# A change to a kernel

A Trainium2 kernel in raw Bass. Each change is traced through the code before it is run; then its result is given, and at the end why.

## The inputs

From the reference program:

~~~python
D_MODEL = 1024
BATCH = 1
SEQ = 256
DEPTH = 1
N_META = 16
CHUNK = 128
PAD_FRONT = CHUNK - N_META
D_MIX = D_MODEL
RET_HEADS = 4
RET_DK = D_MIX // 2 // RET_HEADS
RET_DV = D_MIX // 2 // RET_HEADS
MLSTM_HEADS = 4
MLSTM_DH = D_MIX // 2 // MLSTM_HEADS
CONV_K = 5
N_EXPERTS = 16
EC_CAPACITY = 2
D_FF = 128 * ((8 * D_MODEL // 3 + 127) // 128)
ROPE_BASE = 10000.0
EPS = 1e-6
NEG = -1e30
RET_QK = RET_HEADS * RET_DK
RET_V = RET_HEADS * RET_DV
ML_W = MLSTM_HEADS * MLSTM_DH
N_GATES = 4 * MLSTM_HEADS
PROJ_SIZES = (RET_QK, RET_QK, RET_V, RET_V, ML_W, ML_W, ML_W, ML_W, N_GATES)
PROJ_COLS = sum(PROJ_SIZES)
SPLIT_AT = tuple(int(s) for s in np.cumsum(PROJ_SIZES)[:-1])
DEPTH_2 = 2
N_EVEN = (DEPTH_2 + 1) // 2
N_ODD = DEPTH_2 // 2
NEG_INF = -1e30
Q_BLOCK = 128
FOX_WIDTH = D_MODEL // 2
FOX_HEAD_DIM = 64
FOX_HEADS = FOX_WIDTH // FOX_HEAD_DIM
SC_WIDTH = D_MODEL - FOX_WIDTH
SC_GROUPS = SC_WIDTH // 64
SC_K = 3
LRU_WIDTH = D_MODEL
LRU_BW = 256
RG_CONV_K = 4
def setup_inputs(seed=0):
    out = dict(first_inputs(seed))
    for name, value in second_inputs(seed + 1).items():
        if name != "x":
            out[name + "_2"] = value
    return out
def setup_inputs(seed=0):
    import zlib
    import numpy as np
    out = dict(_drawn_inputs(seed))
    spreads = {}
    factors = {'conv_b': 4.062,
     'g_mix_post_2': 2.719,
     'g_cross_pre_2': 3.533,
     'g_cross_post_2': 3.046,
     'g_ffn_pre_2': 2.792,
     'g_ffn_post_2': 4.259,
     'c_conv_b_2': 4.679,
     'c_b_a_2': 60.135,
     'c_b_i_2': 23.503}
    for name, (base, spread) in spreads.items():
        noise = np.random.default_rng([zlib.crc32(name.encode()), seed]).standard_normal(out[name].shape)
        drawn = base * np.exp(spread * noise) if base else spread * noise
        out[name] = jnp.asarray(drawn.astype(out[name].dtype))
    for name, factor in factors.items():
        out[name] = (out[name] * factor).astype(out[name].dtype)
    return out
~~~

## The kernel

This version passes the check below. Parts that the changes do not touch are left out, as marked.

~~~python
from contextlib import ExitStack
import numpy as np
import concourse.bass as bass
from concourse import mybir
P = 128
F32 = mybir.dt.float32
F32R = mybir.dt.float32r
U32 = mybir.dt.uint32
ALU = mybir.AluOpType
ACT = mybir.ActivationFunctionType
AX = mybir.AxisListType
D = 1024
# ... lines 13 to 16 left out
TT = (T + P - 1) // P
ROWS = [min(P, T - P * i) for i in range(TT)]
H = 4
EXP = 16
# ... lines 21 to 52 left out
def constants():
# ... lines 54 to 56 left out
    c["ident"] = np.eye(P, dtype=f)
# ... lines 58 to 62 left out
    half = 64
    inv = 10000.0 ** (-np.arange(half, dtype=f) / half)
# ... lines 65 to 91 left out
def build(nc, t, out, upto=99):
    with ExitStack() as ctx:
# ... lines 94 to 99 left out
        def S(name):
            if name not in sems:
                sems[name] = ctx.enter_context(nc.semaphore(name))
            return sems[name]
        bank = [ctx.enter_context(nc.psum_tensor(f"bank{i}", [P, 512], F32)) for i in range(8)]
        W = sb("weight_ring", SLOTS * SLOT)
        ident = sb("ident", P)
# ... lines 107 to 128 left out
        def tiles(ap, n):
            return ap.rearrange("p (t n) -> p t n", t=n)
# ... lines 131 to 181 left out
        aff = z(TT * EXP, 24896)
# ... lines 183 to 248 left out
                self.last[bank_no] = (taker, self.taken[taker])
                return len(self.entries) - 1
        pj = Projections()
        A_FIRST = [pj.add(k % 2, "act") for k in range(32)]
        A_OUT = [pj.add(k % 4, "dve") for k in range(8)]
        if True:
            C = {}
            for L in range(2):
                if L == 0:
                    for k in range(12):
                        C["ab", k] = pj.add(k % 4, "act")
                    for k in range(4):
                        C["mix_out", 0, k] = pj.add(k % 4, "act")
                else:
                    for k in range(5):
                        C["c_in", k] = pj.add(k % 4, "act")
                    for k in range(8):
                        C["c_gates", k] = pj.add(k % 4, "act")
                    for k in range(5, 8):
                        C["c_in", k] = pj.add(k % 4, "act")
                    for k in range(4):
                        C["mix_out", 1, k] = pj.add(k % 4, "act")
                for k in range(4):
                    C["xq", L, k] = pj.add(k % 4, "act")
                for k in range(4):
                    C["xo", L, k] = pj.add(k % 4, "act")
                for k in range(FT // 2):
                    C["gate", L, k] = pj.add((2 * k) % 4, "dve")
                    C["up", L, k] = pj.add((2 * k + 1) % 4, "dve")
                for k in range(4):
                    C["down", L, k] = pj.add(k, "act")
        chunk_used = []
        for name, c in C_CHUNKS:
            L = int(name[-1]) if name[-1].isdigit() else None
            if name == "ab":
                entry = C["ab", c]
            elif name in ("ab_out", "c_out"):
                entry = C["mix_out", 0 if name == "ab_out" else 1, c]
            elif name == "c_in":
                entry = C["c_in", (c + 4) % 8]
            elif name in ("c_a", "c_i"):
                entry = C["c_gates", 3 if name == "c_a" else 7]
            elif name[:-1] == "down" and c < FT // 2 - 1:
                chunk_used.append((S("ffn_down_used"), L * (FT // 2 - 1) + c + 1))
                continue
            elif name[:-1] == "down":
                entry = C["down", L, 3]
            else:
                entry = C[name[:-1], L, c]
            chunk_used.append((S("proj_ready"), entry + 1))
        c_index = {key: k for k, key in enumerate(C_CHUNKS)}
        def is_split(k):
            name, c = C_CHUNKS[k]
            if name == "c_in":
                return c in (5, 6, 7, 0)
            return {"ab": 1 <= c <= 5, "ab_out": True, "c_out": True, "xq": c > 0, "xo": True, "gate": c > 0,
                    "up": True, "down": True}.get(name.rstrip("01"), False)
        split_chunks = [k for k in range(len(C_CHUNKS)) if is_split(k)]
        split_index = {k: n for n, k in enumerate(split_chunks)}
        POOL_TILES = 5
        def raw_slot(k):
            return W[:, (k % CSLOTS) * SLOT:(k % CSLOTS + 1) * SLOT]
        highs = rounded("weights_high_ring", "weight_ring", CSLOTS * SLOT, PSLOTS * SLOT)
        lows = rounded("weights_low_ring", "weight_ring", (CSLOTS + PSLOTS) * SLOT, PSLOTS * SLOT)
        x_high = rounded("input_high", "weight_ring", (CSLOTS + 2 * PSLOTS) * SLOT, SLOT)
        x_low_ffn = rounded("input_low_ffn", "squares", 0, SLOT)
        x_low_pre = rounded("input_low_pre", "arena", 12288, SLOT)
        x_low_out = rounded("input_low_out", "arena", 14336, SLOT)
        def part(ring, n):
            return ring[:, (n % PSLOTS) * SLOT:(n % PSLOTS + 1) * SLOT]
        def chunk_landed(eng, key):
            k = c_index[key]
            s = k % CSLOTS
            eng.wait_ge(landed(s), 16 * (A_USES[s] + B_USES[s] + k // CSLOTS + 1))
            return s
        def taken_after(who, k):
            return sum(1 for e in pj.entries[:k + 1] if e[1] == who)
        def pe_bank_free(pe, k):
            before = pj.entries[k][2]
            if before:
# ... lines 329 to 334 stand in the diff
        def _(sp):
            x, meta = t["x"][0], t["meta_tokens"]
            xt = tiles(xtok, TT)
            sp.dma_start(xt[0:META, 0, :], meta).then_inc(S("x_landed"), 16)
            sp.dma_start(xt[META:P, 0, :], x[0:P - META, :]).then_inc(S("x_landed"), 16)
            sp.dma_start(xt[:, 1, :], x[P - META:2 * P - META, :]).then_inc(S("x_landed"), 16)
            sp.dma_start(xt[0:META, 2, :], x[2 * P - META:SEQ, :]).then_inc(S("x_landed"), 16)
            w_in = t["w_in"][0].rearrange("(t p) n -> p t n", p=P)
            w_out = t["w_out"][0].rearrange("(t p) n -> p t n", p=P)
            sp.dma_start(tiles(GW[:], KT), w_in[:, :, 4096:4112]).then_inc(S("gate_w_landed"), 16)
            for tile, group in enumerate(VEC_ROWS):
                for name, n in group:
                    at = VEC_AT[name][1]
                    src = t[name]
                    flat = src.rearrange(" ".join("abc"[:len(src.shape)]) + " -> (" + " ".join("abc"[:len(src.shape)]) + ")") \
                        if len(src.shape) > 1 else src
                    sp.dma_start(vrow[at:at + n, tile * P:(tile + 1) * P],
                                   flat.rearrange("(r f) -> r f", f=P)).then_inc(S("vec_landed"), 16)
            sp.wait_ge(S("vec_landed"), 16 * sum(len(g) for g in VEC_ROWS))
            for k, (name, c) in enumerate(A_CHUNKS):
                if k >= SLOTS:
                    sp.wait_ge(S("proj_ready"), 2 * (k - SLOTS + 1))
                src = w_in if name == "w_in" else w_out
                sp.dma_start(tiles(W[:, (k % SLOTS) * SLOT:(k % SLOTS + 1) * SLOT], KT),
                             src[:, :, 256 * c:256 * c + 256]).then_inc(landed(k % SLOTS), 16)
            sp.dma_start(tiles(RW[:], KT), t["w_router"][0].rearrange("(t p) n -> p t n", p=P))\
              .then_inc(S("router_w_landed"), 16)
            if upto < 2:
                return
            sp.wait_ge(S("gates_ready"), 2)
            sp.dma_start(tiles(GW[:, 0:64], KT), t["ab_w_in_2"][0].rearrange("(t p) n -> p t n", p=P)[:, :, 1536:1544])\
              .then_inc(S("fox_w_landed"), 16)
            def expert_slot(s):
                return W[:, s * DFF:(s + 1) * DFF]
            mem = t["mem_2"][0].rearrange("(i p) n -> p i n", p=P)
            def last_a_use(s):
                lo, hi = s * DFF // SLOT, ((s + 1) * DFF - 1) // SLOT
                return max(max(k for k in range(NA) if k % SLOTS == a) for a in range(lo, min(hi, SLOTS - 1) + 1)) + 1
            def gate_load(e, s):
                src = t["w_gate"][0][bass.ds(e, 1)].rearrange("a (t p) n -> t p (a n)", p=P)
                sp.dma_start(expert_slot(s), src[s]).then_inc(landed(s), 16)
            def up_load(e, s):
                src = t["w_up"][0][bass.ds(e, 1)].rearrange("a (t p) n -> t p (a n)", p=P)
                sp.dma_start(expert_slot(s), src[s]).then_inc(landed(s), 16)
            def down_load(e, s):
                src = t["w_down"][0][bass.ds(e, 1)].rearrange("a (p j) n -> p (a j n)", p=P)
                sp.dma_start(expert_slot(s), src[:, s * DFF:(s + 1) * DFF]).then_inc(landed(s), 16)
            def kv_load(e):
                L, c = e // 8, e % 8
                for half in range(2):
                    src = t["w_xkv_2"].rearrange("l (t p) (h c n) -> p l h c t n", p=P, h=2, n=P)
                    src = src[:, bass.ds(L, 1), half, bass.ds(c, 1)]
                    sp.dma_start(tiles(kvw[:], KT)[:, :, half * P:(half + 1) * P],
                                 src.rearrange("p l c t n -> p (l c t) n")).then_inc(S("kv_landed"), 16)
            def rest_of_expert(e):
                for s in range(ESLOTS):
                    sp.wait_ge(S("gate_used"), 8 * e + s + 1)
                    up_load(e, s)
                for s in range(ESLOTS):
                    sp.wait_ge(S("up_used"), 8 * e + s + 1)
                    down_load(e, s)
            for s in range(ESLOTS):
                sp.wait_ge(S("proj_ready"), 2 * last_a_use(s))
                gate_load(0, s)
            sp.wait_ge(S("proj_ready"), 2 * NA)
            sp.dma_start(tiles(memtok, 2), mem).then_inc(S("mem_landed"), 16)
            kv_load(0)
            rest_of_expert(0)
            with sp.Fori(1, EXP) as e:
                for s in range(ESLOTS):
                    sp.wait_ge(S("down_used"), 8 * e - 8 + s + 1)
                    gate_load(e, s)
                sp.wait_ge(S("kv_used"), e)
                kv_load(e)
                rest_of_expert(e)
            if upto < 3:
                return
            def chunk_source(name, c):
                col = slice(256 * c, 256 * c + 256)
                if name == "ab":
# ... lines 415 to 451 left out
        def _(pool):
# ... lines 453 to 464 left out
            for n in range(H * TT):
# ... lines 466 to 470 left out
                blk = dec[0:ROWS[i], h, i, P * i:P * i + ROWS[i]]
                pool.tensor_tensor(blk, blk, ident[0:ROWS[i], 0:ROWS[i]], ALU.add).then_inc(S("decay_ready"), 1)
# ... lines 473 to 501 left out
        def _(pe):
# ... lines 503 to 531 left out
            for i in range(KT):
                if i >= 4:
                    pe.wait_ge(S("xt_taken_act" if i % 2 == 0 else "xt_taken_dve"), i // 2 - 1)
                for j in range(TT):
                    last = pe.transpose(bank[i % 4][:, P * j:P * j + ROWS[j]], xt[0:ROWS[j], j, P * i:P * i + P],
                                        ident[0:ROWS[j], 0:ROWS[j]])
                last.then_inc(S("xt_ready"), 1)
            pe.wait_ge(S("vec_landed"), 16 * sum(len(g) for g in VEC_ROWS))
            for j, n in enumerate(VEC_COUNT):
                last = pe.transpose(bank[4][:, P * j:P * j + n], vrow[0:n, P * j:P * j + P], ident[0:n, 0:n])
# ... lines 542 to 565 left out
            def values_to_tokens(src, dst_bank):
                s3 = tiles(src, H)
                for j in range(TT):
                    for h in range(H):
                        last = pe.transpose(bank[dst_bank + j][0:ROWS[j], P * h:P * h + P],
                                            s3[:, h, P * j:P * j + ROWS[j]], ident[:])
# ... lines 572 to 588 left out
            for j in range(TT):
                last = pe.transpose(bank[3][0:ROWS[j], 8 * j:8 * j + 8], Bb[0:8, P * j:P * j + ROWS[j]], ident[0:8, 0:8])
# ... lines 591 to 593 left out
            def scores(q, k, gate, sem):
                pe.wait_ge(*gate)
                for j in range(TT):
                    last = pe.matmul(bank[4 + j][0:ROWS[j], 0:T], k[:, P * j:P * j + ROWS[j]], q, start=True, stop=True)
# ... lines 598 to 615 left out
            for n in range(8):
# ... lines 617 to 626 left out
                for j in order:
                    lo, hi = span(d, j)
                    pe.matmul(bank[2][:, lo:hi], mv3[0:ROWS[j], j, P * h:P * h + P], pt[0:ROWS[j], j, lo:hi],
                              start=(j == order[0]), stop=(j == order[-1]))
                for j in order:
                    lo, hi = span(d, j)
                    last = pe.matmul(bank[3][0:8, lo:hi], into[0:ROWS[j], 8 * r:8 * r + 8], pt[0:ROWS[j], j, lo:hi],
# ... lines 634 to 636 left out
                    scores(qk[:, h + 1, :], qk[:, H + h + 1, :], (S("m_probs"), n + 1), "m_scores")
            pe.wait_ge(S("recip_ready"), 1)
            for r in range(8):
                if r >= 2:
                    pe.wait_ge(S("recip_taken"), r - 1)
                else:
                    pe.wait_ge(S("num_taken"), 8)
                pe.matmul(bank[2 + r % 2][:, 0:T], pick[0:8, P * r:P * r + P], rowt[0:8, :], start=True, stop=True)\
                    .then_inc(S("recip_bcast"), 1)
            def head_mean(src, first_bank):
                s3 = tiles(src, H)
                for h in range(H):
                    last = pe.matmul(bank[first_bank + h][:, 0:T], ones[:], s3[:, h, :], start=True, stop=True)
                last.then_inc(S("hn_mean"), 1)
            def head_variance(sq, first_bank, n):
                sq3 = tiles(sq, H)
                pe.wait_ge(S("hn_squares"), n + 1)
                for h in range(H):
                    last = pe.matmul(bank[first_bank + h][:, 0:T], ones[:], sq3[:, h, :], start=True, stop=True)
                last.then_inc(S("hn_var"), 1)
            rq3, rk3, rv3 = tiles(rqT, H), tiles(rkT, H), tiles(rv, TT)
            pe.wait_ge(S("rot_out"), 8)
            pe.wait_ge(S("args_ready"), 8)
            for h in range(H):
                scores(rq3[:, h, :], rk3[:, h, :], (S("m_probs"), 8) if h == 0 else (S("r_probs"), h), "r_scores")
                if h == 0:
                    pe.wait_ge(S("hm_ready"), 1)
                    pe.wait_ge(S("proj_taken_act"), 32)
                    head_mean(HM, 0)
                if h == 2:
                    head_variance(hm_squares, 0, 0)
                pt = tiles(SQ[:, (h % 2) * 816:(h % 2 + 1) * 816], TT)
                pe.wait_ge(S("r_probs"), h + 1)
                if h:
                    pe.wait_ge(S("ret_taken"), h)
                for j in range(TT):
                    last = pe.matmul(bank[7][:, 0:T], rv3[0:ROWS[j], j, P * h:P * h + P], pt[0:ROWS[j], j, :],
                                     start=(j == 0), stop=(j == TT - 1))
                last.then_inc(S("ret_ready"), 1)
            pe.wait_ge(S("ret_taken"), H)
            head_mean(RET, 4)
            def out_part(n, first, end):
                k = 16 + n // 2
                if n % 2 == 0 and first == H:
                    chunk_a(k)
                if first == H:
                    pe_bank_free(pe, A_OUT[n])
                w = tiles(W[:, (k % SLOTS) * SLOT:(k % SLOTS + 1) * SLOT], KT)
                for i in range(first, end):
                    if n == 0 and i < H:
                        pe.wait_ge(S("y_ready"), 2 + i)
                    last = pe.matmul(bank[pj.entries[A_OUT[n]][0]][:, 0:T], w[:, i, P * (n % 2):P * (n % 2) + P], u3[:, i, :],
                                     start=(i == H), stop=(i == H - 1))
                if first == 0:
                    last.then_inc(S("proj_ready"), 1)
            pe.wait_ge(S("y_ready"), 1)
            for n in range(4):
                if n == 2:
                    head_variance(SQ[:, 0:H * T], 4, 1)
                out_part(n, H, KT)
            for n in range(KT):
                if n >= 4:
                    out_part(n, H, KT)
                out_part(n, 0, H)
                if n >= 3 and n % 2 == 1:
                    norm_part((n - 3) // 2, T)
            norm_part(3, T)
            if upto < 2:
                return
            pe.wait_ge(S("router_w_landed"), 16)
            rw = tiles(RW[:], KT)
            u23 = tiles(u2, KT)
            for i in range(KT):
                pe.wait_ge(S("norm_out"), 8 + i + 1)
                last = pe.matmul(bank[4][0:EXP, 0:T], rw[:, i, :], u23[:, i, :], start=(i == 0), stop=(i == KT - 1))
            last.then_inc(S("router_ready"), 1)
            pe.wait_ge(S("logits_taken"), 1)
            for j in range(TT):
                last = pe.transpose(bank[4][0:ROWS[j], 16 * j:16 * j + 16], logitsT[0:EXP, P * j:P * j + ROWS[j]], ident[0:EXP, 0:EXP])
            last.then_inc(S("router_ready"), 1)
# ... lines 717 to 723 stand in the diff
            pe.wait_ge(S("mem_landed"), 16)
            m3 = tiles(memtok, 2)
            for b in range(4):
                pe.wait_ge(S("utok_taken"), b + 1)
                for i in range(2):
                    for j in range(2):
# ... lines 730 to 741 stand in the diff
                last = pe.matmul(bank[5 + b][:, 0:272], ones[0:EXP, :], spread[0:EXP, 272 * b:272 * b + 272], start=True, stop=True)
            pe.transpose(bank[4][:, 0:EXP], idx2[0:EXP], ident[0:EXP, 0:EXP])
            pe.transpose(bank[4][:, EXP:2 * EXP], val2[0:EXP], ident[0:EXP, 0:EXP]).then_inc(S("choice_ready"), 1)
            ut3, ste3 = tiles(utok, TT), tiles(STe, TT)
            xs3 = tiles(xs, KT)
            mw3, kw3 = tiles(mwork, KT), tiles(kvw, KT)
            def gather():
                for i in range(KT):
                    for j in range(TT):
                        last = pe.matmul(bank[6][:, CAP * i:CAP * i + CAP], ut3[0:ROWS[j], j, P * i:P * i + P],
                                         ste3[0:ROWS[j], j, :], start=(j == 0), stop=(j == TT - 1))
                last.then_inc(S("xs_ready"), 1)
            def hidden(e, first_bank, sem, use):
                for s in range(ESLOTS):
                    if use == 2:
                        scatter(e, s)
                    pe.wait_ge(landed(s), 48 * e + 16 * (A_USES[s] + use))
                    w = W[:, s * DFF:(s + 1) * DFF].rearrange("p (f j) -> p f j", j=FT)
                    for c, (lo, hi) in enumerate(HCHUNKS):
                        for half in range(2):
                            last = pe.matmul(bank[first_bank + c][MPAD * half:MPAD * half + MPAD, 0:(hi - lo) * HF],
                                             xs3[:, s, :], w[:, lo:hi, HF * half:HF * half + HF],
                                             start=(s == 0), stop=(s == ESLOTS - 1), skip_group_check=True)
                    last.then_inc(S(sem), 1)
            def scatter(e, i):
                if i == 0:
                    pe.wait_ge(S("y_taken"), e + 1)
                    pe.wait_ge(S("se_ready"), e + 1)
                    pe.wait_ge(S("kv_taken"), e + 1)
                else:
                    pe.wait_ge(S("scatter_taken"), 8 * e + i)
                r, c = MPAD * (i // 4), P * (i % 4)
                pe.matmul(bank[7][:, 0:T], ys[r:r + MPAD, c:c + P], Se[r:r + MPAD, :], start=True, stop=True)\
                    .then_inc(S("scatter_ready"), 1)
            pe.wait_ge(S("xs_pads"), 1)
            pe.wait_ge(S("gather_ready"), TT)
            pe.wait_ge(S("ste_ready"), 1)
            gather()
            hid3 = th.rearrange("p (f j) -> p f j", j=HF)
            with pe.Fori(0, EXP) as e:
                pe.wait_ge(S("xs_taken"), e + 1)
                hidden(e, 0, "gate_used", 1)
                hidden(e, 3, "up_used", 2)
                pe.wait_ge(S("scatter_taken"), 8 * e + 8)
                pe.wait_ge(S("kv_landed"), 32 * e + 32)
                pe.wait_ge(S("mwork_ready"), e + 1)
                for i in range(KT):
                    pe.matmul(bank[7][:, 0:256], kw3[:, i, 0:P], mw3[:, i, :], start=(i == 0), stop=(i == KT - 1))
                for m in range(2):
                    for i in range(KT):
                        last = pe.matmul(bank[7][:, 256 + P * m:256 + P * m + P], mw3[:, i, P * m:P * m + P], kw3[:, i, P:2 * P],
                                         start=(i == 0), stop=(i == KT - 1))
                last.then_inc(S("kv_used"), 1)
                pe.wait_ge(S("ste_ready"), e + 2)
                gather()
                pe.wait_ge(S("hid_ready"), 3 * e + 3)
                for j in range(HF):
                    last = pe.transpose(bank[j // 4][:, P * (j % 4):P * (j % 4) + P], hid3[:, :, j], ident[:])
                    if j % 4 == 3 or j == HF - 1:
                        last.then_inc(S("hidT_ready"), 1)
                pe.wait_ge(S("xs_taken"), e + 2)
                slots = 0
                for j in range(FT):
                    if j < HF and j % 4 == 0:
                        pe.wait_ge(S("hidT_taken"), 3 * e + j // 4 + 1)
                    while slots <= DOWN_SLOT[j]:
                        pe.wait_ge(landed(slots), 48 * e + 16 * (A_USES[slots] + 3))
                        slots += 1
                    at = P * (j % HF) + MPAD * (j // HF)
                    for half in range(2):
                        last = pe.matmul(bank[6][MPAD * half:MPAD * half + MPAD, :], hidT[:, at:at + MPAD],
                                         W[:, j * D + 512 * half:j * D + 512 * half + 512],
                                         start=(j == 0), stop=(j == FT - 1), skip_group_check=True)
                    if j + 1 in DOWN_END:
                        last.then_inc(S("down_used"), 1)
            for i in range(KT):
                scatter(EXP, i)
            if upto < 3:
                return
            pe.wait_ge(S("scatter_taken"), 8 * (EXP + 1))
# ... lines 822 to 827 left out
            def pair(key, entry, moving, fresh=False, halves=(0, 1)):
# ... lines 829 to 831 left out
                for half in halves:
                    last = column_tile(entry, s, P * half, moving, 256, at=256 * half, wait=False, done=False,
                                       fresh=outs[0] - 8 if fresh and half == 0 else None)
# ... lines 835 to 846 left out
            def transpose_probs(n, src):
# ... lines 848 to 850 left out
                for qi in range(2):
                    for m in range(2):
                        last = pe.transpose(bank[7][:, 256 * m + P * qi:256 * m + P * qi + P],
                                            src[:, 256 * qi + P * m:256 * qi + P * m + P], ident[:])
# ... lines 855 to 869 left out
            def pair3(key, entry, x_low):
# ... lines 871 to 873 left out
                for half in range(2):
                    c = slice(P * half, P * half + P)
                    last = three_passes(bank[pj.entries[entry][0]][:, 256 * half:256 * half + 256],
# ... lines 877 to 883 left out
            for L in range(2):
# ... lines 885 to 937 left out
                else:
# ... lines 939 to 944 left out
                    for k in range(8):
# ... lines 946 to 951 left out
                        for half in range(2):
                            for i in range(2):
                                last = pe.matmul(bank[k % 4][:, 256 * half:256 * half + 256], w[:, 2 * b + i, P * half:P * half + P],
# ... lines 955 to 1024 left out
            for n in range(4):
                j, half = n // 2, n % 2
                for i in range(4):
                    last = pe.transpose(bank[n][:, P * i:P * i + P], x3[:, 4 * half + i, P * j:P * j + P], ident[:])
                last.then_inc(S("out_ready"), 1)
        @block.scalar
        def _(act):
# ... lines 1032 to 1057 left out
            act.dma_start(ident[:], t["ident"]).then_inc(S("ident_landed"), 16)
# ... lines 1059 to 1066 left out
            for i in range(0, KT, 2):
                act.wait_ge(S("xt_ready"), i + 1)
                act.activation(ht3[:, i, :], bank[i % 4][:, 0:T], ACT.Copy).then_inc(S("xt_taken_act"), 1)
# ... lines 1070 to 1095 left out
            def take(k, dst, func=ACT.Copy, scale=1.0, src=None):
# ... lines 1097 to 1100 left out
            def values(dst, first, count):
                d3 = tiles(dst, TT)
                for j in range(TT):
                    act.wait_ge(S("values_ready"), count + j + 1)
                    act.activation(d3[0:ROWS[j], j, :], bank[4 + j][0:ROWS[j], :], ACT.Copy).then_inc(S("values_taken"), 1)
            act.wait_ge(S("pads_ready"), 2)
            mv_T, mo_T, rq_T, rk_T, rv_T, rg_T = (tiles(x, H) for x in (mvT, moT, rqT, rkT, rvT, rgT))
            for k in range(12):
                if k < 8:
                    take(k, qkp[:, k, PAD:PAD + T])
                else:
                    take(k, mv_T[:, k - 8, :])
                decay(k)
                if 2 <= k < 10:
                    act.wait_ge(S("conv_ready"), k - 1)
                    act.activation(sq8[:, k - 2, :], qk[:, k - 2, :], ACT.Tanh, scale=0.5).then_inc(S("conv_tanh"), 1)
            act.wait_ge(S("xt_ready"), KT)
            values(mv, 4, 0)
            for k in range(12, 24):
                dst = (rq_T, rk_T, rv_T)[(k - 12) // 4][:, k % 4, :]
                take(k, dst, scale=float(P) ** -0.5 if k < 16 else 1.0)
            values(rv, 4, TT)
            act.wait_ge(S("stab_ready"), 1)
            act.activation(Mr[0:8], Mr[0:8], ACT.Exp, scale=-1.0).then_inc(S("floor_ready"), 1)
            act.wait_ge(S("decay_ready"), H * TT)
            num3 = tiles(NUM, 8)
            def unit_exps(n):
                h, d = n // 2, n % 2
                pt = tiles(SQ[:, (n % 2) * 816:(n % 2 + 1) * 816], TT)
                act.wait_ge(S("args_ready"), n + 1)
                for j in range(TT):
                    lo, hi = (P * j, T) if d == 0 else (0, min(T, P * (j + 1)))
                    last = act.activation(pt[0:ROWS[j], j, lo:hi], pt[0:ROWS[j], j, lo:hi], ACT.Exp, scale=-1.0)
                last.then_inc(S("unit_exps"), 1)
            unit_exps(0)
            for n in range(8):
                h, d = n // 2, n % 2
                if n < 7:
                    unit_exps(n + 1)
                k = 24 + n
                if k < 28:
                    take(k, mo_T[:, k - 24, :], ACT.Tanh, 0.5)
                else:
                    take(k, rg_T[:, k - 28, :])
                act.wait_ge(S("num_ready"), n + 1)
                act.activation(num3[:, 4 * d + h, :], bank[2][:, 0:T], ACT.Copy).then_inc(S("num_taken"), 1)
            act.wait_ge(S("proj_taken_act"), 32)
            act.activation(QK[:, 0:H * T], rgT, ACT.Tanh, scale=0.5).then_inc(S("rg_tanh"), 1)
            log_exp_set()
            def hn_squares(src, sq, n):
                act.wait_ge(S("hn_centred"), n + 1)
                act.activation(sq, src, ACT.Square).then_inc(S("hn_squares"), 1)
            def hn_rstd(dst, first_bank, n):
                act.wait_ge(S("hn_var"), n + 1)
                ln = tiles(dst, H)
                for h in range(H):
                    last = act.activation(ln[:, h, :], bank[first_bank + h][:, 0:T], ACT.Ln, bias=eps, scale=1.0 / P)
                after(last)
                act.activation(dst, dst, ACT.Exp, scale=-0.5).then_inc(S("hn_rstd"), 1)
            ret3 = tiles(RET, H)
            for h in range(H):
                if h == 1:
                    hn_squares(HM, hm_squares, 0)
                if h == 3:
                    hn_rstd(hm_rstd, 0, 0)
                act.wait_ge(S("ret_ready"), h + 1)
                act.activation(ret3[:, h, :], bank[7][:, 0:T], ACT.Copy).then_inc(S("ret_taken"), 1)
            hn_squares(RET, SQ[:, 0:H * T], 1)
            hn_rstd(ret_rstd, 4, 1)
            if upto < 2:
                return
            squares(ht3, T, ("proj_taken_dve", 0))
            rstd(T)
            a3 = tiles(aff, TT)
            act.wait_ge(S("router_max"), 2)
            for j in range(TT):
                last = act.activation(a3[0:ROWS[j], j, :], bank[4][0:ROWS[j], 16 * j:16 * j + 16], ACT.Exp,
                                      bias=smax[0:ROWS[j], j:j + 1], accum_out=ssum[0:ROWS[j], j:j + 1])
                last.then_inc(S("router_exps"), 1)
            ut3 = tiles(utok, TT)
# ... lines 1181 to 1187 stand in the diff
                act.activation(mT[:, 512 * b:512 * b + 512], bank[b][:], ACT.Copy).then_inc(S("mem_taken"), 1)
            act.wait_ge(S("mem_taken"), 4)
            act.wait_ge(S("norm_out"), 16)
            squares(tiles(mT, KT), 256)
            rstd(256)
            act.wait_ge(S("norm_sum"), 3)
            act.memzero(ys).then_inc(S("y_taken"), 1)
            act.memzero(small[0:8, 176:177]).then_inc(S("kv_taken"), 1)
            def take_xs(count):
                act.wait_ge(S("xs_ready"), count)
                act.activation(tiles(xs, KT)[:, :, 0:CAP], tiles(bank[6][:, 0:KT * CAP], KT), ACT.Copy).then_inc(S("xs_taken"), 1)
            take_xs(1)
            with act.Fori(0, EXP) as e:
                act.wait_ge(S("gate_used"), 8 * e + 8)
                for c, (lo, hi) in enumerate(HCHUNKS):
                    act.activation(th[:, HF * lo:HF * hi], bank[c][:, 0:HF * (hi - lo)], ACT.Tanh, scale=0.5)\
                       .then_inc(S("gate_tanh"), 1)
                act.wait_ge(S("kv_used"), e + 1)
                act.activation(kT2[:, bass.ds(256 * e, 256)], bank[7][:, 0:256], ACT.Copy)
                act.activation(v2[:, bass.ds(256 * e, 256)], bank[7][:, 256:512], ACT.Copy).then_inc(S("kv_taken"), 1)
                take_xs(e + 2)
                for b in range(3):
                    act.wait_ge(S("hidT_ready"), 3 * e + b + 1)
                    n = min(4, HF - 4 * b) * P
                    act.activation(hidT[:, 512 * b:512 * b + n], bank[b][:, 0:n], ACT.Copy).then_inc(S("hidT_taken"), 1)
                act.wait_ge(S("down_used"), 8 * e + 8)
                act.activation(ys, bank[6][:], ACT.Copy).then_inc(S("y_taken"), 1)
            if upto < 3:
                return
            x3, hn3, y3 = tiles(xT, KT), tiles(hN, KT), tiles(yT, KT)
            log_exp_set()
            act.wait_ge(S("scatter_ready"), 8 * (EXP + 1))
            squares(ht3[:, :, META:T], 256, ("scatter_taken", 8 * EXP))
            rstd(256)
            outs = [8 * 5]
            def pre_norm():
                squares(x3, 256, ("norm_out", outs[0] - 8))
                rstd(256)
                outs[0] += 8
            def post_norm(entries):
                for n, k in enumerate(entries):
                    proj_ready(act, k)
                    b = bank[pj.entries[k][0]]
                    squares_pair(n, tiles(b[:], 2), 256)
                    act.activation(hN[:, 512 * n:512 * n + 512], b[:], ACT.Copy).then_inc(S("proj_taken_act"), 1)
                rstd(256)
                outs[0] += 8
            def att_softmax(n, buf, scale, from_bank):
                act.wait_ge(S("att_max"), n + 1)
                for qi in range(2):
                    src = (bank[4 + n % 2] if from_bank else buf)[:, 256 * qi:256 * qi + 256]
                    last = act.activation(buf[:, 256 * qi:256 * qi + 256], src, ACT.Exp,
                                          bias=smax[:, 2 * (n % 2) + qi:2 * (n % 2) + qi + 1], scale=scale,
                                          accum_out=ssum[:, 2 * (n % 2) + qi:2 * (n % 2) + qi + 1])
                    last.then_inc(S("att_exps"), 1)
            def take_probs(n, dst):
                act.wait_ge(S("pt_ready"), n + 1)
                act.activation(dst, bank[7][:], ACT.Copy).then_inc(S("pt_taken"), 1)
            for L in range(2):
                pre_norm()
                if L == 0:
                    act.wait_ge(S("magnitudes"), 4)
                    after(act.activation(frow2[0:8], frow2[0:8], ACT.Exp, scale=-1.0))
                    act.activation(frow2[0:8], frow2[0:8], ACT.Ln, bias=1.0).then_inc(S("log_terms"), 1)
                    for k in range(6):
                        dst = (fq, fk, fv)[k // 2]
                        take(C["ab", k], dst[:, 512 * (k % 2):512 * (k % 2) + 512], src=lambda b: b[:])
                    att_softmax(0, fox_e[0], 1.0, False)
                    for n in range(8):
                        if n < 7:
                            att_softmax(n + 1, fox_e[(n + 1) % 2], 1.0, False)
                        take_probs(n, fox_pt[n % 2])
                        if n < 6:
                            dst = (fb, fc, fu)[n // 2]
                            take(C["ab", 6 + n], dst[:, 512 * (n % 2):512 * (n % 2) + 512], src=lambda b: b[:])
                        if n % 2 == 1:
                            act.wait_ge(S("att_out"), n + 1)
                            ins = act.activation(y3[:, n // 2, :], bank[4][:, 0:256], ACT.Copy)
                            ins.then_inc(S("att_out_taken"), 1)
                    act.wait_ge(S("att_out_taken"), 4)
                else:
# ... lines 1269 to 1273 left out
                    def gelu_in(k):
# ... lines 1275 to 1278 left out
                        act.activation(lgate[:, 512 * k:512 * k + 512], b[:], ACT.Copy).then_inc(S("proj_taken_act"), 1)
# ... lines 1280 to 1317 left out
                for n in range(n0, n0 + 4):
# ... lines 1319 to 1322 left out
                    act.activation(xo[:, 512 * (n % 4):512 * (n % 4) + 512], bank[6][:], ACT.Copy).then_inc(S("att_out_taken"), 1)
# ... lines 1324 to 1334 left out
            for n in range(4):
                j, half = n // 2, n % 2
                act.wait_ge(S("out_ready"), n + 1)
                act.activation(tiles(yT, 2)[:, j, 512 * half:512 * half + 512], bank[n][:], ACT.Copy).then_inc(S("out_rows"), 1)
        @block.vector
        def _(dve):
# ... lines 1341 to 1424 left out
            def unit_args(n):
# ... lines 1426 to 1431 left out
                for j in range(TT):
                    if d == 0:
                        lo, hi = P * j, T
                        bar = bar_fwd[0:ROWS[j], 0:T - P * j]
                    else:
                        lo, hi = 0, min(T, P * (j + 1))
                        bar = bar_bwd[0:ROWS[j], 256 - P * j:256 - P * j + hi]
                    last = dve.scalar_tensor_tensor(out=pt[0:ROWS[j], j, lo:hi], in0=bank[7][0:ROWS[j], lo:hi],
                                                    scalar=acol[0:ROWS[j], 8 * j + r:8 * j + r + 1], in1=bar,
                                                    op0=ALU.subtract, op1=ALU.max)
                last.then_inc(S("args_ready"), 1)
            def unit_probs(n):
# ... lines 1444 to 1447 left out
                for j in range(TT):
                    lo, hi = (P * j, T) if d == 0 else (0, min(T, P * (j + 1)))
                    v = pt[0:ROWS[j], j, lo:hi]
                    last = dve.scalar_tensor_tensor(out=v, in0=v, scalar=MLSTM_C, in1=bank[4 + j][0:ROWS[j], lo:hi],
# ... lines 1452 to 1464 left out
            for j in range(TT):
                last = dve.tensor_copy(acol[0:ROWS[j], 8 * j:8 * j + 8], bank[3][0:ROWS[j], 8 * j:8 * j + 8])
# ... lines 1467 to 1506 left out
            for h in range(H):
# ... lines 1508 to 1511 left out
                for j in range(TT):
                    last = dve.tensor_tensor(pt[0:ROWS[j], j, :], dec[0:ROWS[j], h, j, :], bank[4 + j][0:ROWS[j], 0:T], ALU.mult)
# ... lines 1514 to 1544 left out
            dve.tensor_reduce(smax[0:ROWS[2], 2:3], b3[0:ROWS[2], 2:3, :], AX.X, ALU.max, negate=True).then_inc(S("router_max"), 1)
            dve.wait_ge(S("router_exps"), TT)
            dve.reciprocal(ssum[:, 0:2], ssum[:, 0:2])
            after(dve.reciprocal(ssum[0:ROWS[2], 2:3], ssum[0:ROWS[2], 2:3]))
            a3 = tiles(aff, TT)
            for j in range(TT):
                last = dve.tensor_scalar(a3[0:ROWS[j], j, :], a3[0:ROWS[j], j, :], ssum[0:ROWS[j], j:j + 1], None, ALU.mult)
            last.then_inc(S("aff_ready"), 1)
            dve.wait_ge(S("affT_ready"), 1)
# ... lines 1554 to 1841 left out
~~~

## The check

Each version is built for the chip and then run in the instruction-level simulator with its race detector on. The run must end, and the outputs must be finite and agree with the reference within bounds. A version can fail by a data race, a semaphore race, a deadlock, NaN or inf, wrong values, a read of memory that it has not written, or a refusal by the build. The simulator fills memory that was never written with NaN and refuses most reads of bytes that still belong to an earlier tile. The race detector takes semaphore waits and drains, with what follows from them, as order. Queue order serves between TensorE's matmuls and transposes, except in the row-tile case below; on another engine it does not order a compute instruction's write after an earlier compute instruction's read, whatever the distance. It also counts as data races, when nothing orders them, two engines on one PSUM bank and 32-partition quadrant, reads included; two matmuls from different row tiles of one tiling mode into one bank and quadrant; and two Pool instructions in which different Q7 cores both read or both write the same 16 partitions, the cores being counted from each operand's start partition. A wait on an engine's compute instruction covers its earlier compute instructions. Most reads of SBUF or PSUM bytes last written under another tensor's name are refused, padding included.

## Change 1, to the kernel above

~~~diff
--- before.py
+++ after.py
@@ -329,6 +329,7 @@
                 pe.wait_ge(S(f"proj_taken_{before[0]}"), before[1])
         def proj_ready(eng, k):
             eng.wait_ge(S("proj_ready"), k + 1)
+        UTOK_BANKS = [0, 1, 2, 3, 6, 4]
         MLSTM_C = 0.25 * float(P) ** -0.5
         block = ctx.enter_context(nc.Block())
         @block.sync
@@ -717,7 +718,13 @@
             pe.wait_ge(S("proj_taken_dve"), KT)
             for n in range(2 * TT):
                 j, half = n // 2, n % 2
-                b = [0, 1, 2, 3, 5, 6][n]
+                b = UTOK_BANKS[n]
+                if n == 3:
+                    pe.wait_ge(S("aff_ready"), 1)
+                    a3 = tiles(aff, TT)
+                    for j in range(TT):
+                        last = pe.transpose(bank[5][0:EXP, P * j:P * j + ROWS[j]], a3[0:ROWS[j], j, :], ident[0:ROWS[j], 0:ROWS[j]])
+                    last.then_inc(S("affT_ready"), 1)
                 for i in range(4):
                     last = pe.transpose(bank[b][0:ROWS[j], P * i:P * i + P], u23[:, 4 * half + i, P * j:P * j + ROWS[j]], ident[:])
                 last.then_inc(S("utok_ready"), 1)
@@ -730,12 +737,7 @@
                         last = pe.transpose(bank[b][:, 256 * i + P * j:256 * i + P * j + P],
                                             m3[:, j, P * (2 * b + i):P * (2 * b + i) + P], ident[:])
                 last.then_inc(S("mem_ready"), 1)
-            pe.wait_ge(S("aff_ready"), 1)
             pe.wait_ge(S("utok_taken"), 6)
-            a3 = tiles(aff, TT)
-            for j in range(TT):
-                last = pe.transpose(bank[5][0:EXP, P * j:P * j + ROWS[j]], a3[0:ROWS[j], j, :], ident[0:ROWS[j], 0:ROWS[j]])
-            last.then_inc(S("affT_ready"), 1)
             norm_sum(256)
             pe.wait_ge(S("spread_ready"), 1)
             for b in range(2):
@@ -1181,7 +1183,7 @@
             for n in range(2 * TT):
                 j, half = n // 2, n % 2
                 act.wait_ge(S("utok_ready"), n + 1)
-                act.activation(ut3[0:ROWS[j], j, 512 * half:512 * half + 512], bank[[0, 1, 2, 3, 5, 6][n]][0:ROWS[j], :], ACT.Copy)\
+                act.activation(ut3[0:ROWS[j], j, 512 * half:512 * half + 512], bank[UTOK_BANKS[n]][0:ROWS[j], :], ACT.Copy)\
                    .then_inc(S("utok_taken"), 1)
             for b in range(4):
                 act.wait_ge(S("mem_ready"), b + 1)
~~~

### Trace

1. The hunks, in order.
- Hunk 1: a new list `UTOK_BANKS = [0, 1, 2, 3, 6, 4]`, defined before the engine blocks.
- Hunk 2 (PE): the utok bank comes from the list, so n=4 moves from bank 5 to 6 and n=5 from bank 6 to 4. At n == 3 a new block waits `aff_ready`, transposes `aff` into bank 5 and increments `affT_ready`.
- Hunk 3 (PE): the old `aff_ready` wait, the `a3` view, the `aff` transposes and the `affT_ready` increment go. `utok_taken >= 6` stays.
- Hunk 4 (ACT): the copy into `utok` reads `bank[UTOK_BANKS[n]]`.

2. Sizes. The token loads fill 16 meta rows plus 112 of x, then 128, then the last 16. The final slice is `xt[0:META, 2, :]`, with SEQ = 256. So T = 272, TT = 3, ROWS = [128, 128, 16]. The utok loop runs n = 0..5, with (j, half) = (0,0), (0,1), (1,0), (1,1), (2,0), (2,1).

3. Bank agreement between PE and ACT. Both index the same list: n=0..3 use banks 0..3, n=4 uses 6, n=5 uses 4. The names agree, and the list exists before either block is traced. This closes.

4. Does moving the `aff` transposes earlier create a cycle? PE waits `aff_ready` at n=3. DVE increments it after `dve.wait_ge(S("router_exps"), TT)`. ACT makes those three exps before its utok copies, behind `act.wait_ge(S("router_max"), 2)`. The `router_max` side needs the logits in bank 4, which PE transposed under `router_ready` before this loop. None of these waits needs `utok_ready` 4 or `affT_ready`. DVE waits `affT_ready` only after the `aff_ready` increment. There is no cycle in the printed lines.

5. Is bank 4 free for n=5? It holds the token logits, read by DVE for the maxima and by ACT in `bank[4][0:ROWS[j], 16 * j:16 * j + 16], ACT.Exp`. PE reaches n=5 only after `aff_ready >= 1`, which follows `router_exps` 3. ACT's exps follow `router_max`. Both readers are ordered before the write. The next writes there are `pe.transpose(bank[4][:, 0:EXP], idx2...)`, and they come after `utok_taken >= 6`, so ACT's copy is finished. Bank 4 closes.

6. Is bank 5 safe for `aff`? Its late known readers are ACT's `Ln` reads in `hn_rstd(ret_rstd, 4, 1)`. These precede ACT's router exps on its in-order queue, and the `router_exps` and `aff_ready` waits cover them. With n=4 moved to bank 6, no utok copy touches bank 5 while DVE reads the affinities. The later write to `bank[5 + b]` follows `spread_ready`. What `norm_sum(256)` touches is left out, but it still follows the `aff` transposes and `utok_taken` 6. Nothing printed goes wrong on bank 5.

7. Is bank 6 safe at n=4? The old code wrote bank 6 at n=5. The new write comes one trip earlier but behind the added `aff_ready` wait, and ACT's `Ln` of bank 6 lies before that. It is next rewritten through `bank[5 + b]` with b=1, after `utok_taken` 6. This closes.

8. Operands of the new transposes: `a3[0:ROWS[j], j, :]` is [rows, 16] in SBUF, the identity is [rows, rows], and the output is [16, rows] in bank 5. The last column is 272, inside 512. These are the same operands as in the removed block. `aff` is written by ACT and scaled by DVE under that name before `aff_ready`. They are legal.

9. Do the inner loops leave the utok loop's own variables alone? At n=3, `j, half = n // 2, n % 2` gives j=1, half=1, and b=3. The new block then runs `for j in range(TT):` in the same Python scope. It ends with j = TT - 1 = 2, and nothing restores j before the following line:
`last = pe.transpose(bank[b][0:ROWS[j], P * i:P * i + P], u23[:, 4 * half + i, P * j:P * j + ROWS[j]], ident[:])`.
With j=2 the output is `bank[3][0:16, 128*i:128*i+128]` and the input is `u23[:, 4+i, 256:272]`. The intended output was 128 rows from tokens 128..255. Shapes remain consistent, so the build has no operand mismatch here. At n=4 and n=5 the header resets j to 2, its proper value. Only n=3 is damaged.

10. What ACT then reads. ACT's loop has its own j: at n=3, `j, half = 1, 1`. It waits `utok_ready >= 4`, then copies `bank[3][0:128, :]` into `ut3[0:128, 1, 512:1024]`. PE wrote rows 0..15 in this step, with token 256..271 data. Rows 16..127 of all 512 columns hold whatever bank 3 held before.

11. What did bank 3 hold in rows 16..127? The printed earlier writers are:
- The xt transposes, into `bank[i % 4]` at columns `P*j:P*j+ROWS[j]`, to 272.
- The Bb transposes, at columns 0..23.
- `bank[3][0:8, lo:hi]`, only 8 rows and at most 272 columns.
- `bank[2 + r % 2][:, 0:T]`, to 272.
- `head_mean(HM, 0)` and `head_variance(hm_squares, 0, 0)`, on `[:, 0:T]`.
- `out_part`, also on `[:, 0:T]`.

`A_FIRST` uses banks 0 and 1, and the value transposes read by ACT sit in 4..6. So in the printed code rows 16..127, columns 272..511 of bank 3 have no writer before this copy. In the passing version the n=3 transposes were their first writer. Some PE lines before this point are left out; none printed points to a wider use of bank 3.

12. Consequence. ACT's copy reads 112 rows by 240 columns of PSUM never written, alongside stale projection data in columns 0..271. The values enter `utok`. `gather()` multiplies `ut3[0:ROWS[j], j, ...]` by the selection matrix, so NaN would spread there even where the selector is zero. Were those columns written by an omitted line, the gathered expert inputs would still be wrong for tokens 128..255, features 512..1023.

13. Is there a race at that read? `last.then_inc(S("utok_ready"), 1)` follows PE's four transposes and ACT waits on it. Earlier PE writes to bank 3 are covered by the same wait, and ACT's read precedes `mem_ready` for b=3 through `utok_taken >= 4`. The access is ordered; its contents are the fault.

14. Remaining places. Semaphore totals are unchanged: `utok_ready` 6, `affT_ready` 1. The removed `aff_ready` wait has its counterpart at n=3, earlier on the same queue, so `norm_sum` and the spread matmuls stay behind it.

15. Weighing. The reused `j` is certain on every schedule and is met at ACT's n=3 copy, before any output exists. The first symptom is a read of PSUM bytes nothing has written. NaN on the way is the close alternative, since never-written memory is filled with NaN; finite wrong values follow only if an unseen line wrote those columns. The forecast is failure by a read of unwritten memory.

Verdict before the run: it reads memory that it has not written, or goes out of bounds (chance of passing: 2 in 100).

### Result

The version read memory that it had not written, or went out of bounds.

~~~text
RuntimeError: Attempt to read data for psum tensor bank3 (id: 4) accessed memory that's partially uninitialized
~~~

## Trying a fix

Step 9 found this fault: the inner loop over `j` inside the `n == 3` block leaves j = 2. The message's `bank3` is `bank[b]` at n = 3, partially uninitialized because PE filled 16 rows while ACT copies 128. The inner loop needs its own variable name.

~~~diff
--- before.py
+++ after.py
@@ -723,6 +723,6 @@
                     pe.wait_ge(S("aff_ready"), 1)
                     a3 = tiles(aff, TT)
-                    for j in range(TT):
-                        last = pe.transpose(bank[5][0:EXP, P * j:P * j + ROWS[j]], a3[0:ROWS[j], j, :], ident[0:ROWS[j], 0:ROWS[j]])
+                    for m in range(TT):
+                        last = pe.transpose(bank[5][0:EXP, P * m:P * m + ROWS[m]], a3[0:ROWS[m], m, :], ident[0:ROWS[m], 0:ROWS[m]])
                     last.then_inc(S("affT_ready"), 1)
                 for i in range(4):
~~~

With the inner variable renamed, n = 3 keeps j = 1, so all 128 rows and 512 columns of bank 3 are written before ACT's copy. No count or wait changes. The remaining risk is a fault hidden so far: the earlier use of bank 5, or bank 4 at n = 5, against a reader in left-out lines. The printed waits order both banks, so a pass is likely. Chance of passing: 85 in 100.

The patched version passed the check.

The run confirms that the renamed index cures the fault in the simulator; the patched version was not run on a chip. The patch adds no order and gives up nothing of the change: the new bank list and the earlier `aff` transposes stay. The pass does not show which printed wait protects banks 4, 5 and 6. No other printed place shows the same slip.

## Why change 1 failed

A Python `for` opens no scope: its name keeps the last value until the name is bound again. Before the change the `aff` loop stood after the utok loop, where that leftover value reached no utok transpose.

A chip would be harmed (not run): by the Trainium skill's page on PSUM its data persists across executes, so `gather()` would multiply stale values into the expert inputs.

The trace in hindsight. The forecast was right. Step 9 decided it by following j through the inner loop, and step 11 turned the missing rows into unwritten columns. Steps 4 to 7, 11 and 12 leaned on left-out lines: the body of `norm_sum`, some PE lines before the loop and some DVE lines around the router are not printed. The message settles the doubt of steps 11 and 12 whether an omitted line had filled those columns. The patched version keeps the new bank list and the earlier transposes, so the closings of steps 4 to 8 on order and banks 4, 5 and 6 agree with its pass in the simulator.

To carry over. When a block with its own loop is moved inside another unrolled Python loop, check whether it rebinds a name that later lines of the outer body still use, and compare the rows written with the rows the consumer reads.
